# A change to a kernel

A Trainium2 kernel in Tile for eight cores. Each change is traced through the code before it is run; then its result is given, and at the end why.

## The inputs

From the reference program:

~~~python
D_MODEL = 2048
BATCH = 1
SEQ = 256
DEPTH = 1
CHUNK = 64
Q_BLOCK = 128
EPS = 1e-6
MIX_WIDTH = D_MODEL
N_GROUPS = 4
GROUP_WIDTH = MIX_WIDTH // N_GROUPS
CONV_WIDTH = 3
POOL_WINDOWS = (2, 4, 8, 16)
POOL_GROUP_DIM = GROUP_WIDTH // len(POOL_WINDOWS)
GLA_HEADS = 4
GLA_VALUE_DIM = GROUP_WIDTH // GLA_HEADS
GLA_KEY_DIM = GLA_VALUE_DIM // 2
GLA_RANK = 16
GLA_TAU = 16.0
FOX_HEADS = 4
FOX_HEAD_DIM = GROUP_WIDTH // FOX_HEADS
FOX_GATE_BIAS = 3.0
D_FF = -(-8 * D_MODEL // (3 * 256)) * 256
IN_SPLITS = (
    GROUP_WIDTH, GROUP_WIDTH, GROUP_WIDTH,
    GROUP_WIDTH,
    GLA_HEADS * GLA_KEY_DIM, GLA_HEADS * GLA_KEY_DIM, GROUP_WIDTH, GROUP_WIDTH, GLA_RANK,
    GROUP_WIDTH, GROUP_WIDTH, GROUP_WIDTH, FOX_HEADS,
)
IN_COLS = sum(IN_SPLITS)
kernel_name = 'hybrid_conv_pool_gla_fox_trunk'
_first_inputs = setup_float32
_narrow_inputs = setup_float32
~~~

The reference program's inputs, by name, type and shape, before any split over the cores:

~~~text
x: bfloat16 [1, 256, 2048]
norm_mix_g: bfloat16 [1, 2048]
w_in: bfloat16 [1, 2048, 5140]
conv_w: bfloat16 [1, 3, 1, 512]
pool_w: bfloat16 [1, 4, 128, 128]
pool_scale: bfloat16 [1, 512]
gla_w_decay: bfloat16 [1, 16, 256]
gla_b_decay: bfloat16 [1, 256]
gla_out_g: bfloat16 [1, 128]
fox_q_g: bfloat16 [1, 128]
fox_k_g: bfloat16 [1, 128]
fox_b_f: bfloat16 [1, 4]
w_out: bfloat16 [1, 2048, 2048]
norm_ffn_g: bfloat16 [1, 2048]
w_gate: bfloat16 [1, 2048, 5632]
w_up: bfloat16 [1, 2048, 5632]
w_down: bfloat16 [1, 5632, 2048]
~~~

## The kernel

This version passes the check below.

~~~python
import contextlib
import numpy as np
import ml_dtypes
from concourse import bass, mybir
BF = mybir.dt.bfloat16
F32 = mybir.dt.float32
U8 = mybir.dt.uint8
AF = mybir.ActivationFunctionType
OP = mybir.AluOpType
AX = mybir.AxisListType
EPS = 1e-6
ALL = ("core_a", "core_b", "hbm")
O_CB, O_CC, O_CH, O_PU = 0, 512, 1024, 1536
O_GQ, O_GK, O_GV, O_GG, O_GA = 2048, 2304, 2560, 3072, 3584
O_FQ, O_FK, O_FV, O_FF = 3600, 4112, 4624, 5136
def input_shard_spec():
    return {
        "w_out": (None, None, ALL),
        "w_gate": (None, None, ALL),
        "w_up": (None, None, ALL),
        "w_down": (None, None, ALL),
        "norm_ffn_g": (None, ALL),
    }
def _consts():
    t = np.arange(128)
    ident = np.eye(128, dtype=np.float32)
    tri = (t[:, None] <= t[None, :]).astype(np.float32)
    causal = np.where(t[None, :] <= t[:, None], 0.0, -1e30).astype(np.float32)
    cf = np.concatenate([ident, tri, causal], axis=1)
    band = np.zeros((128, 4, 384), np.float32)
    T = np.arange(256)
    for g, w in enumerate((2, 4, 8, 16)):
        full = ((T[:, None] <= T[None, :]) & (T[:, None] > T[None, :] - w)).astype(np.float32)
        full = full / np.minimum(T + 1, w)[None, :].astype(np.float32) - np.eye(256, dtype=np.float32)
        band[:, g, 0:256] = full[0:128, :]
        band[:, g, 256:384] = full[128:256, 128:256]
    ml = np.zeros((128, 384), np.uint8)
    mu = np.zeros((128, 256), np.uint8)
    S = np.arange(256)
    full_l = S[:, None] <= S[None, :]
    full_u = (S[:, None] > S[None, :]) & (S[:, None] // 64 == S[None, :] // 64)
    ml[:, 0:256] = full_l[0:128, :]
    ml[:, 256:384] = full_l[128:256, 128:256]
    mu[:, 0:128] = full_u[0:128, 0:128]
    mu[:, 128:256] = full_u[128:256, 128:256]
    return (
        cf,
        ident.astype(ml_dtypes.bfloat16),
        band.reshape(128, 4 * 384).astype(ml_dtypes.bfloat16),
        np.concatenate([ml, mu], axis=1),
    )
def kernel(tc, ins, outs):
    with tc.manual_schedule():
        _body(tc, ins, outs)
def _body(tc, ins, outs):
    nc = tc.nc
    out = outs[0]
    V, A, G, T, S = nc.vector, nc.scalar, nc.gpsimd, nc.tensor, nc.sync
    groups = [list(range(8))]
    pid = nc.partition_id()
    role = pid % 4
    pr = pid // 4
    cf_np, ib_np, band_np, msk_np = _consts()
    cf_d = nc.inline_tensor(cf_np, name="cf")
    ib_d = nc.inline_tensor(ib_np, name="ib")
    band_d = nc.inline_tensor(band_np, name="band")
    msk_d = nc.inline_tensor(msk_np, name="msk")
    SYNC = mybir.DependencyInfo(mybir.DependencyClass.Sync, mybir.DependencyReason.DATA)
    x = ins["x"][0]
    win = ins["w_in"][0].rearrange("(kt p) n -> p kt n", p=128)
    with contextlib.ExitStack() as es:
        P = es.enter_context(tc.tile_pool(name="sb", bufs=1))
        FT = es.enter_context(tc.tile_pool(name="ft", bufs=1))
        PS = es.enter_context(tc.tile_pool(name="ps", bufs=1, space=bass.MemoryType.PSUM))
        def mmt():
            return PS.tile([128, 512], F32, name="mm", tag="mm", bufs=6)
        def tpt(dt=BF):
            return PS.tile([128, 1024] if dt == BF else [128, 512], dt, name="tp", tag="tp", bufs=2)
        xs = P.tile([128, 16, 256], BF, name="xs")
        xg = P.tile([128, 16, 256], BF, name="xg")
        ysl = [P.tile([128, 2, 128], BF, name=f"ysl{b}") for b in range(2)]
        yall = [P.tile([128, 8, 256], BF, name=f"yall{b}") for b in range(2)]
        wo = P.tile([128, 16, 256], BF, name="wo")
        wgu = P.tile([128, 16, 1408], BF, name="wgu")
        wr = P.tile([128, 12288], BF, name="wr")
        wd = wr[:, 0:10240].rearrange("p (r t n) -> p r t n", r=8, t=5)
        wdt = wr[:, 10240:12288].rearrange("p (r n) -> p r n", r=8)
        xown = P.tile([128, 2, 256], BF, name="xown")
        gmix = P.tile([16, 128], BF, name="gmix")
        gm = P.tile([128, 16], F32, name="gm")
        gffn = P.tile([128, 2], BF, name="gffn")
        cf = P.tile([128, 384], F32, name="cf")
        identf, trif, causal = cf[:, 0:128], cf[:, 128:256], cf[:, 256:384]
        identb = P.tile([128, 128], BF, name="identb")
        t3 = P.tile([128, 384], BF, name="t3")
        cmask = P.tile([128, 384], F32, name="cmask")
        onesb = P.tile([128, 128], BF, name="onesb")
        onesf = P.tile([128, 128], F32, name="onesf")
        epst = P.tile([128, 1], F32, name="epst")
        rtok = P.tile([128, 2], F32, name="rtok")
        rb = P.tile([128, 256], F32, name="rb")
        rd = P.tile([128, 2, 128], F32, name="rd")
        junk = P.tile([128, 128], F32, name="junk")
        warm = P.tile([128, 512], BF, name="warm")
        wq_ = wr[:, 0:4096].rearrange("p (k n) -> p k n", k=16)
        wk_ = wr[:, 4096:8192].rearrange("p (k n) -> p k n", k=16)
        wv_ = wr[:, 8192:12288].rearrange("p (k n) -> p k n", k=16)
        w4_ = wgu[:, :, 448:704]
        w0 = P.tile([128, 16, 16], BF, name="w0")
        par = P.tile([128, 12], BF, name="par")
        bf_ = P.tile([128, 4], BF, name="bf_")
        wdec = P.tile([16, 128], BF, name="wdec")
        msk = P.tile([128, 640], U8, name="msk")
        bt = P.tile([128, 2, 384], BF, name="bt")
        pw = P.tile([128, 2, 128], BF, name="pw")
        bdec, og, qg, cw, psc = par[:, 0:1], par[:, 1:2], par[:, 2:4], par[:, 4:10].rearrange("p (a j) -> p a j", a=2), par[:, 10:12]
        A.dma_start(out=identb[:], in_=ib_d[:, :])
        for c in range(2):
            S.dma_start_transpose(out=xs[:, 8 * c : 8 * c + 8, :], in_=x[:, 1024 * c : 1024 * (c + 1)])
        b0, b1, b3 = role % 2, role // 2, role // 3
        def sel(r0, r1, r2, r3):
            e = b0 * (r1 - r0) + b1 * (r2 - r0) + b3 * (r3 - r2 - r1 + r0) + r0
            return e
        half = sel(128, 256, 256, 256)
        def wl(dst, base, n, mid=lambda: None):
            off = S.snap(base + pr * half).with_bounds(min_val=0, max_val=5140 - n)
            for a, b in ((0, 8), (8, 16)):
                S.dma_start(out=dst[:, a:b, :], in_=win[:, a:b, bass.ds(off, n)])
                if a == 0:
                    mid()
        wl(
            wq_,
            sel(O_GQ, O_CC, O_PU, O_FQ),
            256,
            lambda: S.dma_start(out=w0[:], in_=win[:, :, bass.ds(S.snap(sel(O_GA, 5124, 5124, 5124)).with_bounds(min_val=0, max_val=5124), 16)]),
        )
        wl(wk_, sel(O_GK, O_CH, O_PU, O_FK), 256)
        vb = S.snap(sel(O_GV, O_CB, O_PU, O_FV) + pr * 256).with_bounds(min_val=0, max_val=4884)
        for a, b in ((0, 8), (8, 16)):
            S.dma_start(out=wv_[:, a:b, :], in_=win[:, a:b, bass.ds(vb, 256)])
        G.memset(warm[:], 0.0)
        G.dma_start(out=gmix[:], in_=ins["norm_mix_g"][0].rearrange("(k p) -> k p", p=128))
        G.dma_start(out=cf[:], in_=cf_d[:, :])
        G.memset(onesf[:], 1.0)
        G.memset(epst[:], EPS)
        G.memset(onesb[:], 1.0)
        G.memset(t3[:, 256:384], 1.0)
        G.memset(cmask[:, 128:256], 0.0)
        G.dma_start(out=bdec, in_=ins["gla_b_decay"][0][bass.ds(pr * 128, 128)].unsqueeze(1))
        G.dma_start(out=wdec[:], in_=ins["gla_w_decay"][0][:, bass.ds(pr * 128, 128)])
        G.dma_start(out=qg[:, 0:1], in_=ins["fox_q_g"][0].unsqueeze(1))
        G.dma_start(out=bf_[:], in_=ins["fox_b_f"][0].partition_broadcast(128))
        G.dma_start(out=qg[:, 1:2], in_=ins["fox_k_g"][0].unsqueeze(1))
        G.dma_start(out=msk[:], in_=msk_d[:, :])
        G.dma_start(out=og, in_=ins["gla_out_g"][0].unsqueeze(1))
        for i in range(2):
            G.tensor_copy(t3[:, 128 * i : 128 * i + 128], trif)
            G.tensor_copy(cmask[:, 256 * i : 256 * i + 128], causal)
        def heat(n, w=512, pw_=None):
            pw_ = mmt() if pw_ is None else pw_
            for _ in range(n):
                T.matmul(pw_[:, 0:w], lhsT=warm[:, 0:128], rhs=warm[:, 0:w], start=True, stop=True)
        def rsq(o, i, scale, tmp):
            A.activation(tmp, i, AF.Ln, bias=epst[0 : tmp.shape[0]], scale=scale)
            A.activation(o, tmp, AF.Exp, scale=-0.5)
        sst = P.tile([128, 2], F32, name="sst")
        tln = P.tile([128, 2], F32, name="tln")
        def prep_rd():
            for b in range(2):
                V.tensor_scalar(rd[:, b, :], identf, rtok[:, b : b + 1], None, OP.mult)
        def prep_rb():
            pb = tpt(F32)
            for b in range(2):
                T.matmul(pb[:, 128 * b : 128 * b + 128], lhsT=onesf[:], rhs=rd[:, b, :], start=True, stop=True)
            V.tensor_copy(rb[:], pb[:, 0:256])
        def prep():
            A.preload_act_table_set("natural_log_exp_and_others")
            gps = tpt()
            T.transpose(gps[:, 0:16], gmix[:], identb[0:16, 0:16])
            V.tensor_copy(gm[:], gps[:, 0:16])
            pgr = [mmt(), mmt()]
            for kt in range(16):
                if kt == 8:
                    heat(1)
                for b in range(2):
                    xb = xs[:, kt, 128 * b : 128 * b + 128]
                    T.matmul(pgr[b][:, 0:128], lhsT=xb, rhs=xb, start=(kt == 0), stop=(kt == 15))
                if kt % 3 == 2:
                    A.activation(xg[:, kt, :], xs[:, kt, :], AF.Copy, scale=gm[:, kt : kt + 1])
                else:
                    V.tensor_scalar(xg[:, kt, :], xs[:, kt, :], gm[:, kt : kt + 1], None, OP.mult)
            heat(3)
            for b in range(2):
                V.scalar_tensor_tensor(junk[:], pgr[b][:, 0:128], 1.0, identf, OP.mult, OP.mult, accum_out=sst[:, b : b + 1])
            rsq(rtok[:], sst[:], 1.0 / 2048, tln[:])
        rb2 = rb[:].unsqueeze(1).broadcast_to([128, 2, 256])
        def v2(ps):
            return ps[:].rearrange("p (a t) -> p a t", a=2)
        def zT(ps, off, w, c0, n):
            for kt in range(16):
                T.matmul(ps[0:n, off : off + 256], lhsT=w[:, kt, c0 : c0 + n], rhs=xg[:, kt, :], start=(kt == 0), stop=(kt == 15))
        def zN(ps, off, w, n, b):
            for kt in range(16):
                T.matmul(ps[:, off : off + n], lhsT=xg[:, kt, 128 * b : 128 * b + 128], rhs=w[:, kt, 0:n], start=(kt == 0), stop=(kt == 15))
        def mm_k(ps, w, j, k0, k1):
            for kt in range(k0, k1):
                T.matmul(ps[:, 0:256], lhsT=w[:, kt, 128 * j : 128 * j + 128], rhs=xg[:, kt, :], start=(kt == 0), stop=(kt == 15))
        def gla(p, W):
            sc = W.tile([128, 2, 384], BF, name="sc")
            V.memset(sc[:], 0.0)
            S.dma_start(out=w4_[:, 0:8, :], in_=win[:, 0:8, bass.ds(p * 256 + O_GG, 256)])
            S.dma_start(out=w4_[:, 8:16, :], in_=win[:, 8:16, bass.ds(p * 256 + O_GG, 256)])
            prep()
            wa, wq, wk, wg, wv = w0, wq_, wk_, w4_, wv_
            bdf = W.tile([128, 1], F32, name="bdf")
            pq = mmt()
            mm_k(pq, wq, 0, 0, 8)
            pa = mmt()
            for b in range(2):
                zN(pa, 16 * b, wa, 16, b)
            an = W.tile([128, 2, 16], BF, name="an")
            for b in range(2):
                V.tensor_scalar(an[:, b, :], pa[:, 16 * b : 16 * b + 16], rtok[:, b : b + 1], None, OP.mult)
            prep_rd()
            V.tensor_copy(bdf[:], bdec)
            pat = tpt()
            for b in range(2):
                T.transpose(pat[0:16, 128 * b : 128 * b + 128], an[:, b, :], identb[:])
            aT = W.tile([16, 256], BF, name="aT")
            V.tensor_copy(aT[:], pat[0:16, 0:256])
            prep_rb()
            pl = mmt()
            T.matmul(pl[:, 0:256], lhsT=wdec[:], rhs=aT[:], start=True, stop=True)
            mm_k(pq, wq, 0, 8, 16)
            pk = mmt()
            mm_k(pk, wk, 0, 0, 16)
            ab = W.tile([128, 256], F32, name="ab")
            A.activation(ab[:], pl[:, 0:256], AF.Abs, bias=bdf[:])
            A.activation(ab[:], ab[:], AF.Exp, scale=-1.0)
            A.activation(ab[:], ab[:], AF.Ln, bias=onesf[:, 0:1])
            la = W.tile([128, 256], F32, name="la")
            V.tensor_scalar(la[:], pl[:, 0:256], bdf[:], 0.0, OP.add, OP.min)
            V.tensor_tensor(la[:], la[:], ab[:], OP.subtract)
            C = W.tile([128, 256], F32, name="C")
            V.tensor_tensor_scan(C[:], onesf[:, 0:1].broadcast_to([128, 256]), la[:], 0.0, OP.mult, OP.add)
            C4 = C[:].rearrange("p (n t) -> p n t", n=4)
            D = W.tile([128, 256], F32, name="D")
            D4 = D[:].rearrange("p (n t) -> p n t", n=4)
            V.tensor_tensor(D4, C4, C4[:, :, 31:32].broadcast_to([128, 4, 64]), OP.subtract)
            V.tensor_scalar(D[:], D[:], 1360.0, -1360.0, OP.min, OP.max)
            mid = W.tile([128, 4], F32, name="mid")
            V.tensor_scalar(mid[:].unsqueeze(2), C4[:, :, 31:32], 1.0 / 16, None, OP.mult)
            Ep = W.tile([128, 256], BF, name="Ep")
            En = W.tile([128, 256], BF, name="En")
            EX = W.tile([128, 4, 128], BF, name="EX")
            A.activation(EX[:, 0, 0:64], C[:, 0:64], AF.Exp, scale=-1.0 / 16, bias=mid[:, 1:2])
            A.activation(EX[:, 1, :], C[:, 0:128], AF.Exp, scale=-1.0 / 16, bias=mid[:, 2:3])
            A.activation(EX[:, 2, :], C[:, 0:128], AF.Exp, scale=-1.0 / 16, bias=mid[:, 3:4])
            A.activation(EX[:, 3, 0:64], C[:, 128:192], AF.Exp, scale=-1.0 / 16, bias=mid[:, 3:4])
            A.activation(En[:], D[:], AF.Exp, scale=-1.0 / 16)
            A.activation(Ep[:], D[:], AF.Exp, scale=1.0 / 16)
            qT = W.tile([128, 256], BF, name="qT")
            kT = W.tile([128, 256], BF, name="kT")
            V.scalar_tensor_tensor(qT[:], pq[:, 0:256], 0.125, rb[:], OP.mult, OP.mult)
            V.tensor_copy(EX[:, 0, 64:128], En[:, 64:128])
            V.tensor_copy(EX[:, 3, 64:128], En[:, 192:256])
            V.tensor_tensor(kT[:], pk[:, 0:256], rb[:], OP.mult)
            QL = W.tile([128, 256], BF, name="QL")
            QU = W.tile([128, 256], BF, name="QU")
            KL = W.tile([128, 256], BF, name="KL")
            KU = W.tile([128, 256], BF, name="KU")
            KX = W.tile([128, 4, 128], BF, name="KX")
            V.tensor_tensor(QL[:], qT[:], Ep[:], OP.mult)
            V.tensor_tensor(KL[:], kT[:], En[:], OP.mult)
            V.tensor_tensor(KX[:, 0:3, :], EX[:, 0:3, :], kT[:, 0:128].unsqueeze(1).broadcast_to([128, 3, 128]), OP.mult)
            V.tensor_tensor(KX[:, 3, :], EX[:, 3, :], kT[:, 128:256], OP.mult)
            V.tensor_tensor(QU[:], qT[:], En[:], OP.mult)
            V.tensor_tensor(KU[:], kT[:], Ep[:], OP.mult)
            vt = W.tile([128, 2, 256], BF, name="vt")
            pv = [mmt(), mmt()]
            def vm(b, k0, k1):
                for kt in range(k0, k1):
                    T.matmul(pv[b][:, 0:256], lhsT=xg[:, kt, 128 * b : 128 * b + 128], rhs=wv[:, kt, :], start=(kt == 0), stop=(kt == 15))
            vm(0, 0, 8)
            vm(1, 0, 8)
            vm(0, 8, 16)
            pss = [mmt(), mmt()]
            pus = [tpt(F32), tpt(F32)]
            for h in range(2):
                r0, r1 = 64 * h, 64 * h + 64
                ps = pss[h]
                T.matmul(ps[:, 0:64], lhsT=KL[r0:r1, 0:128], rhs=QL[r0:r1, 0:64], start=True, stop=True)
                T.matmul(ps[:, 64:128], lhsT=KX[r0:r1, 0, :], rhs=QL[r0:r1, 64:128], start=True, stop=True)
                T.matmul(ps[:, 128:192], lhsT=KX[r0:r1, 1, :], rhs=QL[r0:r1, 128:192], start=True, stop=True)
                T.matmul(ps[:, 192:256], lhsT=KX[r0:r1, 2, :], rhs=QL[r0:r1, 192:256], start=True, stop=True)
                T.matmul(ps[:, 256:320], lhsT=KL[r0:r1, 128:256], rhs=QL[r0:r1, 128:192], start=True, stop=True)
                T.matmul(ps[:, 320:384], lhsT=KX[r0:r1, 3, :], rhs=QL[r0:r1, 192:256], start=True, stop=True)
            for h in range(2):
                r0, r1 = 64 * h, 64 * h + 64
                for b in range(2):
                    T.matmul(pus[h][:, 128 * b : 128 * b + 128], lhsT=KU[r0:r1, 128 * b : 128 * b + 128], rhs=QU[r0:r1, 128 * b : 128 * b + 128], start=True, stop=True)
            for h in range(2):
                V.copy_predicated(sc[:, h, :], msk[:, 0:384], pss[h][:, 0:384])
            for h in range(2):
                V.copy_predicated(sc[:, h, 0:128], msk[:, 384:512], pus[h][:, 0:128])
                V.copy_predicated(sc[:, h, 256:384], msk[:, 512:640], pus[h][:, 128:256])
            vm(1, 8, 16)
            V.tensor_scalar(vt[:, 0, :], pv[0][:, 0:256], rtok[:, 0:1], None, OP.mult)
            A.activation(vt[:, 1, :], pv[1][:, 0:256], AF.Copy, scale=rtok[:, 1:2])
            pg = [mmt(), mmt()]
            mm_k(pg[0], wg, 0, 0, 8)
            sq = W.tile([128, 2, 256], BF, name="sq")
            rs = W.tile([128, 2, 256], F32, name="rs")
            og_ = W.tile([128, 2, 256], F32, name="og_")
            po = mmt()
            for b in range(2):
                for h in range(2):
                    d = po[:, 256 * b + 128 * h : 256 * b + 128 * h + 128]
                    T.matmul(d, lhsT=vt[:, 0, 128 * h : 128 * h + 128], rhs=sc[:, h, 128 * b : 128 * b + 128], start=True, stop=(b == 0))
                    if b:
                        T.matmul(d, lhsT=vt[:, 1, 128 * h : 128 * h + 128], rhs=sc[:, h, 256:384], start=False, stop=True)
            A.activation(sq[:].rearrange("p b f -> p (b f)"), po[:], AF.Square)
            mm_k(pg[1], wg, 1, 0, 5)
            pn = tpt(F32)
            T.matmul(pn[:], lhsT=onesb[:], rhs=sq[:].rearrange("p b f -> p (b f)"), start=True, stop=True)
            rsf = rs[:].rearrange("p b f -> p (b f)")
            rsq(rsf, pn[:], 1.0 / 128, rsf)
            A.preload_act_table_set("silu_and_others")
            V.scalar_tensor_tensor(og_[:].rearrange("p b f -> p (b f)"), po[:], og, rsf, OP.mult, OP.mult)
            mm_k(pg[1], wg, 1, 5, 8)
            mm_k(pg[0], wg, 0, 8, 16)
            mm_k(pg[1], wg, 1, 8, 16)
            gz = W.tile([128, 2, 256], F32, name="gz")
            sg = W.tile([128, 2, 256], F32, name="sg")
            for j in range(2):
                V.tensor_tensor(gz[:, j, :], pg[j][:, 0:256], rb[:], OP.mult)
                A.activation(sg[:, j, :], gz[:, j, :], AF.Silu)
            for j in range(2):
                for b in range(2):
                    V.tensor_tensor(ysl[b][:, j, :], og_[:, b, 128 * j : 128 * j + 128], sg[:, j, 128 * b : 128 * b + 128], OP.mult)
        def fox(p, W):
            prep()
            wf, wq, wk, wv = w0[:, :, 12:16], wq_, wk_, wv_
            sq = [[W.tile([128, 256], BF, name=f"sq{i}{j}") for j in range(2)] for i in range(2)]
            rs = [[W.tile([128, 256], F32, name=f"rs{i}{j}") for j in range(2)] for i in range(2)]
            zn = [[W.tile([128, 256], BF, name=f"zn{i}{j}") for j in range(2)] for i in range(2)]
            def vm_k(ps, b, k0, k1):
                for kt in range(k0, k1):
                    T.matmul(ps[:, 0:256], lhsT=xg[:, kt, 128 * b : 128 * b + 128], rhs=wv[:, kt, :], start=(kt == 0), stop=(kt == 15))
            def nsq(i, j):
                A.activation(sq[i][j][:], pz[i][j][:, 0:256], AF.Square)
            def nh(i, j):
                pn = tpt(F32)
                T.matmul(pn[:, 0:256], lhsT=onesb[:], rhs=ed[:], start=True, stop=False)
                T.matmul(pn[:, 0:256], lhsT=onesb[:], rhs=sq[i][j][:], start=False, stop=True)
                A.activation(rs[i][j][:], pn[:, 0:256], AF.Ln, scale=1.0 / 128)
                A.activation(rs[i][j][:], rs[i][j][:], AF.Exp, scale=-0.5)
            def nz(i, j):
                V.scalar_tensor_tensor(zn[i][j][:], pz[i][j][:, 0:256], qg[:, i : i + 1], rs[i][j][:], OP.mult, OP.mult)
            lfb = [[W.tile([128, 2, 128], BF, name=f"lfb{h}{i}") for i in range(2)] for h in range(2)]
            def fbias(h):
                pl = mmt()
                for i in range(2):
                    T.matmul(pl[:, 0:384], lhsT=lfb[h][i][:, 0, :], rhs=t3[:], start=(i == 0), stop=False)
                    T.matmul(pl[:, 256:384], lhsT=lfb[h][i][:, 1, :], rhs=t3[:, 0:128], start=False, stop=False)
                return pl
            def logits(h, pl):
                T.matmul(pl[:, 0:128], lhsT=zn[0][h][:, 0:128], rhs=zn[1][h][:, 0:128], start=False, stop=False)
                T.matmul(pl[:, 128:384], lhsT=zn[0][h][:, 128:256], rhs=zn[1][h][:, :], start=False, stop=True)
            l = [W.tile([128, 384], F32, name=f"l{h}") for h in range(2)]
            mx = [W.tile([128, 2], F32, name=f"mx{h}") for h in range(2)]
            sm = [W.tile([128, 2], F32, name=f"sm{h}") for h in range(2)]
            e = [W.tile([128, 384], F32, name=f"e{h}") for h in range(2)]
            pb = [W.tile([128, 384], BF, name=f"pb{h}") for h in range(2)]
            pT = [W.tile([128, 384], BF, name=f"pT{h}") for h in range(2)]
            def softl(h, pl):
                V.scalar_tensor_tensor(l[h][:], pl[:, 0:384], 128.0**-0.5, cmask[:], OP.mult, OP.add)
            def softmax(h):
                V.tensor_reduce(mx[h][:, 1:2], l[h][:, 128:384], AX.X, OP.max, negate=True)
                A.activation(e[h][:, 128:384], l[h][:, 128:384], AF.Exp, bias=mx[h][:, 1:2], accum_out=sm[h][:, 1:2])
                V.tensor_reduce(mx[h][:, 0:1], l[h][:, 0:128], AX.X, OP.max, negate=True)
                A.activation(e[h][:, 0:128], l[h][:, 0:128], AF.Exp, bias=mx[h][:, 0:1], accum_out=sm[h][:, 0:1])
            def softnorm(h):
                V.reciprocal(sm[h][:], sm[h][:])
                V.tensor_scalar(pb[h][:, 0:128], e[h][:, 0:128], sm[h][:, 0:1], None, OP.mult)
                V.tensor_scalar(pb[h][:, 128:384], e[h][:, 128:384], sm[h][:, 1:2], None, OP.mult)
            def ptrans(h):
                pt = tpt()
                for i in range(3):
                    T.transpose(pt[:, 128 * i : 128 * i + 128], pb[h][:, 128 * i : 128 * i + 128], identb[:])
                A.copy(pT[h][:], pt[:, 0:384])
            pz = [[None, None], [None, None]]
            pz[0] = [mmt(), mmt()]
            for j in range(2):
                mm_k(pz[0][j], wq, j, 0, 8)
            pf = mmt()
            for b in range(2):
                zN(pf, 4 * b, wf, 4, b)
            mt = W.tile([128, 2], F32, name="mt")
            V.tensor_scalar(mt[:], sst[:], 128.0 * EPS / 2048, 128.0 * EPS * EPS, OP.mult, OP.add)
            ed = W.tile([128, 256], BF, name="ed")
            for b in range(2):
                V.tensor_scalar(ed[:, 128 * b : 128 * b + 128], identb[:], mt[:, b : b + 1], None, OP.mult)
            for j in range(2):
                mm_k(pz[0][j], wq, j, 8, 16)
            fz = W.tile([128, 2, 4], F32, name="fz")
            for b in range(2):
                V.scalar_tensor_tensor(fz[:, b, :], pf[:, 4 * b : 4 * b + 4], rtok[:, b : b + 1], bf_[:], OP.mult, OP.add)
            fl = W.tile([128, 2, 4], F32, name="fl")
            A.activation(fl[:], fz[:], AF.Abs)
            A.activation(fl[:], fl[:], AF.Exp, scale=-1.0)
            A.activation(fl[:], fl[:], AF.Ln, bias=onesf[:, 0:1])
            V.scalar_tensor_tensor(fl[:], fz[:], 0.0, fl[:], OP.min, OP.subtract)
            fsel = W.tile([128, 2, 2], F32, name="fsel")
            V.tensor_scalar(fsel[:], fl[:, :, bass.ds(p * 2, 2)], -(128.0**0.5), None, OP.mult)
            fhi = W.tile([128, 2, 2], BF, name="fhi")
            flo = W.tile([128, 2, 2], F32, name="flo")
            V.tensor_copy(fhi[:], fsel[:])
            V.tensor_tensor(flo[:], fsel[:], fhi[:], OP.subtract)
            for h in range(2):
                for i, f in enumerate((fhi, flo)):
                    V.tensor_copy(lfb[h][i][:], f[:, :, h : h + 1].broadcast_to([128, 2, 128]))
            nsq(0, 0)
            nsq(0, 1)
            pz[1] = [mmt(), mmt()]
            mm_k(pz[1][0], wk, 0, 0, 8)
            nh(0, 0)
            nz(0, 0)
            mm_k(pz[1][1], wk, 1, 0, 8)
            nh(0, 1)
            nz(0, 1)
            pls = [fbias(0), fbias(1)]
            mm_k(pz[1][0], wk, 0, 8, 16)
            nsq(1, 0)
            mm_k(pz[1][1], wk, 1, 8, 13)
            nh(1, 0)
            nz(1, 0)
            mm_k(pz[1][1], wk, 1, 13, 16)
            nsq(1, 1)
            vt = W.tile([128, 2, 256], BF, name="fvt")
            pv = [mmt(), mmt()]
            vm_k(pv[0], 0, 0, 2)
            vm_k(pv[0], 0, 2, 4)
            nh(1, 1)
            logits(0, pls[0])
            softl(0, pls[0])
            nz(1, 1)
            vm_k(pv[0], 0, 4, 10)
            logits(1, pls[1])
            softmax(0)
            softl(1, pls[1])
            softmax(1)
            softnorm(0)
            vm_k(pv[0], 0, 10, 16)
            A.activation(vt[:, 0, :], pv[0][:, 0:256], AF.Copy, scale=rtok[:, 0:1])
            vm_k(pv[1], 1, 0, 8)
            ptrans(0)
            softnorm(1)
            vm_k(pv[1], 1, 8, 16)
            V.tensor_scalar(vt[:, 1, :], pv[1][:, 0:256], rtok[:, 1:2], None, OP.mult)
            py = [mmt(), mmt()]
            ptrans(1)
            for h in range(2):
                for b in range(2):
                    d = py[b][:, 128 * h : 128 * h + 128]
                    T.matmul(d, lhsT=vt[:, 0, 128 * h : 128 * h + 128], rhs=pT[h][:, 128 * b : 128 * b + 128], start=True, stop=(b == 0))
                    if b:
                        T.matmul(d, lhsT=vt[:, 1, 128 * h : 128 * h + 128], rhs=pT[h][:, 256:384], start=False, stop=True)
            V.tensor_copy(ysl[0][:].rearrange("p a t -> p (a t)"), py[0][:, 0:256])
            A.copy(ysl[1][:].rearrange("p a t -> p (a t)"), py[1][:, 0:256])
        def conv(p, W):
            for j in range(3):
                S.dma_start(out=cw[:, :, j], in_=ins["conv_w"][0][j, 0, bass.ds(p * 256, 256)].rearrange("(a p) -> p a", p=128))
            prep()
            prep_rd()
            wc, wh, wb = wq_, wk_, wv_
            zs = []
            for i, w in enumerate((wc, wh, wb)):
                pz = mmt()
                for j in range(2):
                    zT(pz, 256 * j, w, 128 * j, 128)
                if i == 0:
                    prep_rb()
                z = W.tile([128, 2, 256], F32, name=f"cz{i}")
                V.tensor_tensor(z[:], v2(pz), rb2, OP.mult)
                zs.append(z)
                if i == 1:
                    u = W.tile([128, 2, 258], F32, name="u")
                    V.memset(u[:, :, 0:2], 0.0)
                    V.tensor_tensor(u[:, :, 2:258], zs[0][:], zs[1][:], OP.mult)
                    cv = W.tile([128, 2, 256], F32, name="cv")
                    for a in range(2):
                        V.tensor_scalar(cv[:, a, :], u[:, a, 2:258], cw[:, a, 2:3], None, OP.mult)
                        V.scalar_tensor_tensor(cv[:, a, :], u[:, a, 1:257], cw[:, a, 1:2], cv[:, a, :], OP.mult, OP.add)
                        V.scalar_tensor_tensor(cv[:, a, :], u[:, a, 0:256], cw[:, a, 0:1], cv[:, a, :], OP.mult, OP.add)
            for b in range(2):
                tk = slice(128 * b, 128 * b + 128)
                V.tensor_tensor(ysl[b][:], zs[2][:, :, tk], cv[:, :, tk], OP.mult)
        def pool(p, W):
            S.dma_start(out=bt[:], in_=band_d[:, :].rearrange("p (g t) -> p g t", g=4)[:, bass.ds(p * 2, 2), :])
            S.dma_start(out=pw[:], in_=ins["pool_w"][0][bass.ds(p * 2, 2)].rearrange("g c d -> c g d"))
            S.dma_start(out=psc, in_=ins["pool_scale"][0][bass.ds(p * 256, 256)].rearrange("(a p) -> p a", p=128))
            prep()
            wp = wq_
            pz = mmt()
            put = W.tile([128, 2, 256], BF, name="put")
            for b in range(2):
                zN(pz, 256 * b, wp, 256, b)
                V.tensor_scalar(put[:, b, :], pz[:, 256 * b : 256 * b + 256], rtok[:, b : b + 1], None, OP.mult)
            pd = mmt()
            for g in range(2):
                T.matmul(pd[:, 256 * g : 256 * g + 256], lhsT=put[:, 0, 128 * g : 128 * g + 128], rhs=bt[:, g, 0:256], start=True, stop=False)
                T.matmul(pd[:, 256 * g + 128 : 256 * g + 256], lhsT=put[:, 1, 128 * g : 128 * g + 128], rhs=bt[:, g, 256:384], start=False, stop=True)
            dT = W.tile([128, 512], BF, name="dT")
            A.copy(dT[:], pd[:])
            py = mmt()
            for g in range(2):
                T.matmul(py[:, 256 * g : 256 * g + 256], lhsT=pw[:, g, :], rhs=dT[:, 256 * g : 256 * g + 256], start=True, stop=True)
            for b in range(2):
                for g in range(2):
                    V.tensor_scalar(ysl[b][:, g, :], py[:, 256 * g + 128 * b : 256 * g + 128 * b + 128], psc[:, g : g + 1], None, OP.mult)
        bodies = (gla, conv, pool, fox)
        for arm in tc.Switch({e.engine: role for e in (T, V, A, S)}, n=4):
            with tc.tile_pool(name=f"wk{arm}", bufs=1) as W:
                bodies[arm](pr, W)
        wgv = ins["w_gate"][0].rearrange("(kt p) n -> p kt n", p=128)
        wuv = ins["w_up"][0].rearrange("(kt p) n -> p kt n", p=128)
        wdv = ins["w_down"][0].rearrange("(r q) n -> r q n", r=8)
        def gl_(a, b, k0, k1):
            return S.dma_start(out=wgu[:, k0:k1, a:b], in_=wgv[:, k0:k1, a:b])
        def ul_(a, b, k0, k1):
            o = 768 + a if a < 640 else 704
            return S.dma_start(out=wgu[:, k0:k1, o : o + b - a], in_=wuv[:, k0:k1, a:b])
        def dl_(r):
            return S.dma_start(out=wd[:, r, :, :], in_=wdv[r, 0:640, :].rearrange("(t p) n -> p t n", p=128))
        def gated(fs):
            n = G.nop()
            for f in fs:
                tc.add_manual_dep(f().ins, n.ins.name, SYNC)
        S.dma_start(out=wo[:], in_=ins["w_out"][0].rearrange("(kt p) n -> p kt n", p=128))
        S.dma_start(out=xown[:], in_=x[:, bass.ds(pid * 256, 256)].rearrange("(b p) d -> p b d", p=128))
        S.dma_start(out=gffn[:], in_=ins["norm_ffn_g"][0].rearrange("(a p) -> p a", p=128))
        gl_(0, 256, 0, 8)
        gl_(0, 256, 8, 16)
        ul_(0, 256, 0, 8)
        hallt = P.tile([128, 2, 8, 256], BF, name="hall")
        hall = [hallt[:, b] for b in range(2)]
        hida = P.tile([128, 5, 8, 256], BF, name="hida")
        hidt = P.tile([128, 8, 128], BF, name="hidt")
        sall = P.tile([8, 256], F32, name="sall")
        oall = [P.tile([128, 8, n], BF, name=f"oall{n}{i}") for i, n in enumerate((256, 128, 64, 64))]
        h32 = [P.tile([128, 256], F32, name=f"h32{b}") for b in range(2)]
        htok = P.tile([128, 2, 256], F32, name="htok")
        hg = [P.tile([128, 2, 128], BF, name=f"hg{b}") for b in range(2)]
        hsq = P.tile([128, 2, 256], BF, name="hsq")
        srow = P.tile([1, 256], F32, name="srow")
        r2 = P.tile([128, 256], F32, name="r2")
        shared = [yall[0][:], yall[1][:], hallt[:], hida[:], hidt[:], sall[:]] + [o[:] for o in oall]
        with tc.collective(replica_groups=groups, shared_outs=shared, sems=15) as cc:
            sm = list(cc.sems)
            incs = [cc.remote_dma_broadcast_einops(yall[b][:], ysl[b][:].rearrange("p a f -> p (a f)"), remote_sem=sm[b], repeat="R p f -> S p R f") for b in range(2)]
            gated([lambda: ul_(0, 256, 8, 16), lambda: gl_(256, 704, 0, 4)])
            A.preload_act_table_set("natural_log_exp_and_others")
            ktof = (8, 0, 4, 12)
            phs = []
            hinc = []
            pw_ = mmt()
            T.matmul(pw_[:, 0:256], lhsT=warm[:, 0:128], rhs=wgu[:, 15, 0:256], start=True, stop=True)
            heat(8, pw_=pw_)
            for b in range(2):
                cc.wait_inc(sm[b], incs[b], acquire=[yall[b][:]])
                ph = mmt()
                phs.append(ph)
                for ct in range(2):
                    d = ph[:, 128 * ct : 128 * ct + 128]
                    T.matmul(d, lhsT=xown[:, b, 128 * ct : 128 * ct + 128], rhs=identb[:], start=True, stop=False)
                    for r in range(8):
                        for j in range(2):
                            kt = ktof[r % 4] + 2 * (r // 4) + j
                            T.matmul(d, lhsT=wo[:, kt, 128 * ct : 128 * ct + 128], rhs=yall[b][:, r, 128 * j : 128 * j + 128], start=False, stop=(r == 7 and j == 1))
                for ct in range(2):
                    V.tensor_scalar(hg[b][:, ct, :], ph[:, 128 * ct : 128 * ct + 128], gffn[:, ct : ct + 1], None, OP.mult)
                hinc.append(cc.remote_dma_broadcast_einops(hall[b], hg[b][:].rearrange("p a f -> p (a f)"), remote_sem=sm[2 + b], repeat="R p f -> S p R f"))
                A.activation(hsq[:, b, :], ph[:, 0:256], AF.Square)
                V.tensor_copy(h32[b][:], ph[:, 0:256])
            def gu(pg, t, b, up):
                c = 128 * t + (768 if up else 0)
                o = 256 if up else 0
                for kt in range(16):
                    tk = slice(128 * (kt % 2), 128 * (kt % 2) + 128)
                    if b is None:
                        d, r_ = pg[:, o : o + 256].rearrange("p (b f) -> p b f", b=2), hallt[:, :, kt // 2, tk]
                    else:
                        d, r_ = pg[:, o + 128 * b : o + 128 * b + 128], hallt[:, b, kt // 2, tk]
                    T.matmul(d, lhsT=wgu[:, kt, c : c + 128], rhs=r_, start=(kt == 0), stop=(kt == 15))
            def stats():
                pss = mmt()
                for b in range(2):
                    for ct in range(2):
                        T.matmul(pss[0:1, 128 * b : 128 * b + 128], lhsT=onesb[:, 0:1], rhs=hsq[:, b, 128 * ct : 128 * ct + 128], start=(ct == 0), stop=(ct == 1))
                V.tensor_copy(srow[:], pss[0:1, 0:256])
                return cc.remote_dma_broadcast_einops(sall[:], srow[:], remote_sem=sm[4], repeat="R p f -> S (R p) f")
            def restok():
                pht = mmt()
                for b in range(2):
                    for ct in range(2):
                        T.transpose(pht[:, 256 * b + 128 * ct : 256 * b + 128 * ct + 128], h32[b][:, 128 * ct : 128 * ct + 128], identf)
                V.tensor_copy(htok[:].rearrange("p b f -> p (b f)"), pht[:])
            for t in range(6):
                pg = mmt()
                if t == 0:
                    for b in range(2):
                        cc.wait_inc(sm[2 + b], hinc[b], acquire=[hall[b]])
                        gu(pg, t, b, False)
                        gu(pg, t, b, True)
                        if b == 0:
                            sinc = stats()
                            gated(
                                [lambda: gl_(256, 704, 4, 8), lambda: gl_(256, 704, 8, 12), lambda: gl_(256, 704, 12, 16), lambda: ul_(256, 640, 0, 4), lambda: ul_(256, 640, 4, 8), lambda: ul_(256, 640, 8, 12), lambda: ul_(256, 640, 12, 16), lambda: ul_(640, 704, 0, 16)]
                                + [lambda r=r: dl_(r) for r in range(8)]
                                + [lambda i=i: S.dma_start(out=wdt[64 * i : 64 * i + 64], in_=wdv[:, 640:704, :].rearrange("r p n -> p r n")) for i in range(2)]
                            )
                    cc.wait_inc(sm[4], sinc, acquire=[sall[:]])
                    pst = mmt()
                    T.matmul(pst[:, 0:256], lhsT=onesf[0:8, :], rhs=sall[:], start=True, stop=True)
                    rsq(r2[:], pst[:, 0:256], 1.0 / 2048, r2[:])
                    A.preload_act_table_set("silu_and_others")
                else:
                    gu(pg, t, None, False)
                    if t < 5:
                        gu(pg, t, None, True)
                if t < 5:
                    n, pgt, put = 128, pg[:, 0:256], pg[:, 256:512]
                else:
                    n, pgt, put = 64, pg[0:64, 0:256], pg[64:128, 0:256]
                gt = FT.tile([128, 256], F32, name="gt", bufs=2)
                ut = FT.tile([128, 256], F32, name="ut", bufs=2)
                V.tensor_tensor(gt[0:n], pgt, r2[0:n], OP.mult)
                A.activation(gt[0:n], gt[0:n], AF.Silu)
                V.tensor_tensor(ut[0:n], put, r2[128 - n : 128] if t == 5 else r2[:], OP.mult)
                hd = FT.tile([128, 256], BF, name=f"hd{t}")
                if t < 5:
                    V.tensor_tensor(hd[:], gt[:], ut[:], OP.mult)
                else:
                    for b in range(2):
                        V.tensor_tensor(hd[64 * b : 64 * b + 64, 0:128], gt[0:64, 128 * b : 128 * b + 128], ut[0:64, 128 * b : 128 * b + 128], OP.mult)
                dst = hida[:, t, :, :] if t < 5 else hidt[:]
                inc = cc.remote_dma_broadcast_einops(dst, hd[:] if t < 5 else hd[:, 0:128], remote_sem=sm[5 + t], repeat="R p f -> S p R f")
                cc.wait_inc(sm[5 + t], inc, acquire=[dst])
                if t == 1:
                    restok()
            pieces = ((0, 0, 256), (1, 0, 128), (1, 128, 192), (1, 192, 256))
            pos = [mmt() for _ in pieces]
            def down(i, t, r, start, stop):
                b, c0, c1 = pieces[i]
                if t < 5:
                    l_, r_ = hida[:, t, r, 128 * b : 128 * b + 128], wd[:, r, t, c0:c1]
                else:
                    l_, r_ = hidt[64 * b : 64 * b + 64, r, :], wdt[64 * b : 64 * b + 64, r, c0:c1]
                T.matmul(pos[i][:, 0 : c1 - c0], lhsT=l_, rhs=r_, start=start, stop=stop)
            for i, (b, c0, c1) in enumerate(pieces):
                n = c1 - c0
                po = pos[i]
                for t in range(5):
                    for r in range(8):
                        down(i, t, r, i == 0 and t == 0 and r == 0, i > 0 and t == 4 and r == 7)
                if i == 0:
                    for r in range(8):
                        down(0, 5, r, False, r == 7)
                        for k in range(1, len(pieces)):
                            down(k, 5, r, r == 0, False)
                osb = FT.tile([128, n], BF, name=f"osb{i}")
                V.tensor_tensor(osb[:], po[:, 0:n], htok[:, b, c0:c1], OP.add)
                inc = cc.remote_dma_broadcast_einops(oall[i][:], osb[:], remote_sem=sm[11 + i], repeat="R p f -> S p R f")
                cc.wait_inc(sm[11 + i], inc, acquire=[oall[i][:]])
                S.dma_start(out=out[0, 128 * b : 128 * b + 128, :].rearrange("t (r f) -> t r f", r=8)[:, :, c0:c1], in_=oall[i][:])
~~~

## The check

Each version is built for the chip and then run in the instruction-level simulator with its race detector on. The run must end, and the outputs must be finite and agree with the reference within bounds. A version can fail by a data race, a semaphore race, a deadlock, NaN or inf, wrong values, a read of memory that it has not written, or a refusal by the build. The simulator fills memory that was never written with NaN and refuses most reads of bytes that still belong to an earlier tile. Tile gives a tile its slot at its first write; tiles of one tag take their slots in the order in which the code first writes them, while other ready work may be reordered; a deadlock over slots is found when the kernel is built.

## Change 1, to the kernel above

~~~diff
--- before.py
+++ after.py
@@ -83,9 +83,8 @@
         wo = P.tile([128, 16, 256], BF, name="wo")
         wgu = P.tile([128, 16, 1408], BF, name="wgu")
         wr = P.tile([128, 12288], BF, name="wr")
-        wd = wr[:, 0:10240].rearrange("p (r t n) -> p r t n", r=8, t=5)
+        wd = wr[:, 0:10240].rearrange("p (t r n) -> p t r n", r=8, t=5)
         wdt = wr[:, 10240:12288].rearrange("p (r n) -> p r n", r=8)
-        xown = P.tile([128, 2, 256], BF, name="xown")
         gmix = P.tile([16, 128], BF, name="gmix")
         gm = P.tile([128, 16], F32, name="gm")
         gffn = P.tile([128, 2], BF, name="gffn")
@@ -526,29 +525,36 @@
         wgv = ins["w_gate"][0].rearrange("(kt p) n -> p kt n", p=128)
         wuv = ins["w_up"][0].rearrange("(kt p) n -> p kt n", p=128)
         wdv = ins["w_down"][0].rearrange("(r q) n -> r q n", r=8)
-        def gl_(a, b, k0, k1):
-            return S.dma_start(out=wgu[:, k0:k1, a:b], in_=wgv[:, k0:k1, a:b])
-        def ul_(a, b, k0, k1):
-            o = 768 + a if a < 640 else 704
-            return S.dma_start(out=wgu[:, k0:k1, o : o + b - a], in_=wuv[:, k0:k1, a:b])
-        def dl_(r):
-            return S.dma_start(out=wd[:, r, :, :], in_=wdv[r, 0:640, :].rearrange("(t p) n -> p t n", p=128))
+        def gu_(src, o, a, b, k0, k1):
+            return S.dma_start(out=wgu[:, k0:k1, o : o + b - a], in_=src[:, k0:k1, a:b])
+        def gA(k0, k1):
+            return gu_(wgv, 0, 0, 320, k0, k1)
+        def uB(k0, k1):
+            return gu_(wuv, 320, 256, 704, k0, k1)
+        def gB(k0, k1):
+            return gu_(wgv, 768, 320, 704, k0, k1)
+        def uA(k0, k1):
+            return gu_(wuv, 1152, 0, 256, k0, k1)
+        frow = (0, 128, 320, 448, 576)
+        gcol = (0, 128, 768, 896, 1024, 256)
+        ucol = (1152, 1280, 384, 512, 640)
+        def dl_(t):
+            return S.dma_start(out=wd[:, t, :, :], in_=wdv[:, frow[t] : frow[t] + 128, :].rearrange("r p n -> p r n"))
         def gated(fs):
             n = G.nop()
             for f in fs:
                 tc.add_manual_dep(f().ins, n.ins.name, SYNC)
         S.dma_start(out=wo[:], in_=ins["w_out"][0].rearrange("(kt p) n -> p kt n", p=128))
-        S.dma_start(out=xown[:], in_=x[:, bass.ds(pid * 256, 256)].rearrange("(b p) d -> p b d", p=128))
         S.dma_start(out=gffn[:], in_=ins["norm_ffn_g"][0].rearrange("(a p) -> p a", p=128))
-        gl_(0, 256, 0, 8)
-        gl_(0, 256, 8, 16)
-        ul_(0, 256, 0, 8)
+        gA(0, 8)
+        gA(8, 16)
+        uA(0, 8)
         hallt = P.tile([128, 2, 8, 256], BF, name="hall")
         hall = [hallt[:, b] for b in range(2)]
         hida = P.tile([128, 5, 8, 256], BF, name="hida")
         hidt = P.tile([128, 8, 128], BF, name="hidt")
         sall = P.tile([8, 256], F32, name="sall")
-        oall = [P.tile([128, 8, n], BF, name=f"oall{n}{i}") for i, n in enumerate((256, 128, 64, 64))]
+        oall = [P.tile([128, 8, n], BF, name=f"oall{n}{i}") for i, n in enumerate((256, 256))]
         h32 = [P.tile([128, 256], F32, name=f"h32{b}") for b in range(2)]
         htok = P.tile([128, 2, 256], F32, name="htok")
         hg = [P.tile([128, 2, 128], BF, name=f"hg{b}") for b in range(2)]
@@ -556,13 +562,14 @@
         srow = P.tile([1, 256], F32, name="srow")
         r2 = P.tile([128, 256], F32, name="r2")
         shared = [yall[0][:], yall[1][:], hallt[:], hida[:], hidt[:], sall[:]] + [o[:] for o in oall]
-        with tc.collective(replica_groups=groups, shared_outs=shared, sems=15) as cc:
+        with tc.collective(replica_groups=groups, shared_outs=shared, sems=13) as cc:
             sm = list(cc.sems)
             incs = [cc.remote_dma_broadcast_einops(yall[b][:], ysl[b][:].rearrange("p a f -> p (a f)"), remote_sem=sm[b], repeat="R p f -> S p R f") for b in range(2)]
-            gated([lambda: ul_(0, 256, 8, 16), lambda: gl_(256, 704, 0, 4)])
+            gated([lambda: uA(8, 16)])
             A.preload_act_table_set("natural_log_exp_and_others")
             ktof = (8, 0, 4, 12)
             phs = []
+            xo = pid * 2
             hinc = []
             pw_ = mmt()
             T.matmul(pw_[:, 0:256], lhsT=warm[:, 0:128], rhs=wgu[:, 15, 0:256], start=True, stop=True)
@@ -573,7 +580,7 @@
                 phs.append(ph)
                 for ct in range(2):
                     d = ph[:, 128 * ct : 128 * ct + 128]
-                    T.matmul(d, lhsT=xown[:, b, 128 * ct : 128 * ct + 128], rhs=identb[:], start=True, stop=False)
+                    T.matmul(d, lhsT=identb[:], rhs=xs[:, bass.ds(xo + ct, 1), 128 * b : 128 * b + 128], start=True, stop=False)
                     for r in range(8):
                         for j in range(2):
                             kt = ktof[r % 4] + 2 * (r // 4) + j
@@ -584,7 +591,7 @@
                 A.activation(hsq[:, b, :], ph[:, 0:256], AF.Square)
                 V.tensor_copy(h32[b][:], ph[:, 0:256])
             def gu(pg, t, b, up):
-                c = 128 * t + (768 if up else 0)
+                c = ucol[t] if up else gcol[t]
                 o = 256 if up else 0
                 for kt in range(16):
                     tk = slice(128 * (kt % 2), 128 * (kt % 2) + 128)
@@ -612,14 +619,14 @@
                     for b in range(2):
                         cc.wait_inc(sm[2 + b], hinc[b], acquire=[hall[b]])
                         gu(pg, t, b, False)
-                        gu(pg, t, b, True)
                         if b == 0:
                             sinc = stats()
                             gated(
-                                [lambda: gl_(256, 704, 4, 8), lambda: gl_(256, 704, 8, 12), lambda: gl_(256, 704, 12, 16), lambda: ul_(256, 640, 0, 4), lambda: ul_(256, 640, 4, 8), lambda: ul_(256, 640, 8, 12), lambda: ul_(256, 640, 12, 16), lambda: ul_(640, 704, 0, 16)]
-                                + [lambda r=r: dl_(r) for r in range(8)]
-                                + [lambda i=i: S.dma_start(out=wdt[64 * i : 64 * i + 64], in_=wdv[:, 640:704, :].rearrange("r p n -> p r n")) for i in range(2)]
+                                [lambda f=f, k=k: f(k, k + 4) for f in (gB, uB) for k in (0, 4, 8, 12)]
+                                + [lambda t=t: dl_(t) for t in range(5)]
+                                + [lambda i=i: S.dma_start(out=wdt[64 * i : 64 * i + 64], in_=wdv[:, 256:320, :].rearrange("r p n -> p r n")) for i in range(2)]
                             )
+                        gu(pg, t, b, True)
                     cc.wait_inc(sm[4], sinc, acquire=[sall[:]])
                     pst = mmt()
                     T.matmul(pst[:, 0:256], lhsT=onesf[0:8, :], rhs=sall[:], start=True, stop=True)
@@ -654,10 +661,11 @@
             def down(i, t, r, start, stop):
                 b, c0, c1 = pieces[i]
                 if t < 5:
-                    l_, r_ = hida[:, t, r, 128 * b : 128 * b + 128], wd[:, r, t, c0:c1]
+                    l_, r_ = hida[:, t, r, 128 * b : 128 * b + 128], wd[:, t, r, c0:c1]
                 else:
                     l_, r_ = hidt[64 * b : 64 * b + 64, r, :], wdt[64 * b : 64 * b + 64, r, c0:c1]
                 T.matmul(pos[i][:, 0 : c1 - c0], lhsT=l_, rhs=r_, start=start, stop=stop)
+            oinc = []
             for i, (b, c0, c1) in enumerate(pieces):
                 n = c1 - c0
                 po = pos[i]
@@ -671,6 +679,8 @@
                             down(k, 5, r, r == 0, False)
                 osb = FT.tile([128, n], BF, name=f"osb{i}")
                 V.tensor_tensor(osb[:], po[:, 0:n], htok[:, b, c0:c1], OP.add)
-                inc = cc.remote_dma_broadcast_einops(oall[i][:], osb[:], remote_sem=sm[11 + i], repeat="R p f -> S p R f")
-                cc.wait_inc(sm[11 + i], inc, acquire=[oall[i][:]])
-                S.dma_start(out=out[0, 128 * b : 128 * b + 128, :].rearrange("t (r f) -> t r f", r=8)[:, :, c0:c1], in_=oall[i][:])
+                oinc.append(cc.remote_dma_broadcast_einops(oall[b][:, :, c0:c1], osb[:], remote_sem=sm[11 + b], repeat="R p f -> S p R f"))
+                if c1 == 256:
+                    cc.wait_inc(sm[11 + b], sum(oinc), acquire=[oall[b][:]])
+                    S.dma_start(out=out[0, 128 * b : 128 * b + 128, :].rearrange("t (r f) -> t r f", r=8), in_=oall[b][:])
+                    oinc = []
~~~

### Trace

**Step 1. The hunks.**
- `wd` becomes `(t r n)`, same 10240 elements of `wr`. The tile `xown` goes.
- `gl_`/`ul_` become `gA`, `uB`, `gB`, `uA` with tables `frow`, `gcol`, `ucol`. `dl_` now goes by `t`. The `xown` load goes.
- `oall` becomes two `[128, 8, 256]` tiles. `sems` drops from 15 to 13.
- The first gate holds only `uA(8, 16)`. `xo = pid * 2` is new.
- The residual matmul takes `lhsT=identb[:]` and a register-indexed `xs`.
- `gu` takes its column from the tables.
- In trip t = 0, `stats()` and the second gate precede the up half for b = 0. The list of loads is new, and `wdt` reads rows 256:320.
- `down` indexes `wd[:, t, r, ...]`.
- The output broadcasts go to slices of `oall[b]`, with one wait per `b`.

**Step 2. The columns of `wgu`.** D_FF is 22 · 256 = 5632, so a core holds 704 columns. `gA` puts gate 0..319 at 0..319. `uB` puts up 256..703 at 320..767. `gB` puts gate 320..703 at 768..1151. `uA` puts up 0..255 at 1152..1407. These tile 1408 without gap or overlap. Do the tables agree?
- t = 0: gate 0, up 1152, both feature 0.
- t = 1: gate 128, up 1280, both feature 128.
- t = 2: gate 768 is feature 320; up 384 is 256 + 64 = 320.
- t = 3: 896 and 512, both feature 448.
- t = 4: 1024 and 640, both feature 576, ending at 704.
- t = 5: `gcol[5]` = 256 covers columns 256..383, which are gate 256..319 then up 256..319. That gives gate on PSUM partitions 0..63 and up on 64..127, as `pg[0:64]` and `pg[64:128]` read them. `ucol` has five entries, but `if t < 5:` guards the up call.

**Step 3. Down weights.** `frow` = (0, 128, 320, 448, 576) matches the feature starts of t = 0..4, and `wdv[:, 256:320, :]` matches t = 5. `dl_(4)` reads rows 576..703 of 704. Both sides have shape [128, 8, 256]. `down` at t = 2, r = 3 reads `wd[:, 2, 3, c0:c1]`, which holds rows 320..447 of rank 3; `hida[:, 2, 3]` holds those same features from rank 3. The layouts agree.

**Step 4. Are the weights loaded before use, and is any live alias overwritten?** `w4_` is columns 448:704. The early `gA` and `uA` loads write 0..319 and 1152..1407, which miss it. `uB` overlaps it, but is issued after the Switch, against reads that Tile tracks on tile `wgu`. `rhs=wgu[:, 15, 0:256]` needs k = 15, written by `gA(8, 16)`. The up half at t = 0 needs all sixteen k rows of `uA`: `uA(0, 8)` comes early, `uA(8, 16)` in the first gate. `gB` and `uB` are called for k = 0, 4, 8, 12 before t = 2. The defaults in `lambda f=f, k=k: f(k, k + 4)` bind each pair, and `gated` calls with no arguments. All writers precede their readers in the code.

**Step 5. Can the moved gate form a cycle?** The nop is on GpSimd after the broadcast of `srow`, which needs `pss`, which needs `hsq` of both b. `hsq` was written by ScalarE in the earlier loop from `ph`. None of it needs the up half or a gated load. Even if a coarse overlap made the up matmul wait for `gB`, those loads wait on the nop and on earlier work, not on the up half. No cycle appears. The first-write order in tag `mm` stays `pg`, `pss`, `pst`, since the gate half for b = 0 still writes `pg` first.

**Step 6. Bank flags around the move.** `pg` at t = 0 closes each group at kt = 15 before the next opens in that bank; `stats` writes another bank. A later start clears bits but not data, as the Trainium skill's PSUM page states, so finished sums stay.

**Step 7. The residual.** The transposing loads give `xs[p, k, t]` = x[t, 128k + p]. Core pid owns columns 256·pid onward, so k = 2·pid + ct: 0 and 1 on core 0, 6 and 7 on core 3, 14 and 15 on core 7. Index 15 is the last of 16. Identity transposed times `xs` is [column, token], the orientation the old matmul produced. `xs` is written only by the two opening loads; the norm scaling goes to `xg`. Both operands are bf16 in SBUF from partition 0, output fp32 in PSUM, legal for TensorE.

Does the register form build? `pid` already feeds TensorE through `role` in the Switch, and `fl[:, :, bass.ds(p * 2, 2)]` already indexes SBUF by register on VectorE. The operand is [128, 1, 128] against a [128, 128] destination: 128 free elements each. Whether the builder compares rank is not in the printed lines; this remains a small open risk.

**Step 8. Semaphores.** Indices used: 0, 1, 2, 3, 4, then 5..10 for t = 0..5, then 11 and 12. That is 13, the new count.

Trips of the last loop: i = 0 has b = 0, c1 = 256, so it waits on `sm[11]` for one increment and clears `oinc`. i = 1 (c1 = 128) and i = 2 (c1 = 192) only append. i = 3 waits on `sm[12]` for the sum of three. Could a mix of increments meet that wait early? The DMA page of the Trainium skill warns about partial counts when transfers share a semaphore. Here the only wait asks for the complete total, so it passes only after all three from every core have posted. No intermediate wait exists.

**Step 9. Destinations.** The pieces for b = 1 cover columns 0:128, 128:192 and 192:256 of each rank row, disjoint and complete. Slices have shape [128, 8, n], the shape the old tiles had. `osb{i}` has a name per piece, so no source is reused. `acquire=[oall[b][:]]` covers all three before the store, whose two sides are [128, 8, 256]. The slices interleave within a partition; a bounding-range tracker could add ordering among the sends, but no send depends on the wait. `oall[1]` is in `shared`, as before.

**Step 10. Space.** `oall` totals 512 columns before and after, and `xown` frees 1 KiB per partition.

**Step 11. Weighing.** No fault was found. The riskiest new access is the register-indexed `xs` operand on TensorE, closed for data by the two opening transposes and the bound 2·7 + 1 = 15; its build legality rests on matching element counts. Second is the shared `sm[12]`, closed by `sum(oinc)`. The forecast is a pass, with a builder refusal as the main alternative.

Verdict before the run: it passes the check (chance of passing: 77 in 100).

### Result

The version passed the check.

## Why change 1 passed

A near version read memory that it had not written, or went out of bounds:

~~~text
concourse.bass_interp.WorkerFailure: Worker process crashed during simulation: 1 (exit code 1), 2 (exit code 1), 3 (exit code 1), 4 (exit code 1), 5 (exit code 1), 6 (exit code 1), 7 (exit code 1), 8 (exit code 1)
Worker 1 raised RuntimeError: Attempt to read data for sbuf tensor wgu_119 (id: 13) accessed memory that's uninitialized
(The other workers' errors are in this exception's `raised`, and on stderr.)
~~~

From that version to this one:

~~~diff
--- before.py
+++ after.py
@@ -623,5 +623,5 @@
                             sinc = stats()
                             gated(
-                                [lambda k=k: f(k, k + 4) for f in (gB, uB) for k in (0, 4, 8, 12)]
+                                [lambda f=f, k=k: f(k, k + 4) for f in (gB, uB) for k in (0, 4, 8, 12)]
                                 + [lambda t=t: dl_(t) for t in range(5)]
                                 + [lambda i=i: S.dma_start(out=wdt[64 * i : 64 * i + 64], in_=wdv[:, 256:320, :].rearrange("r p n -> p r n")) for i in range(2)]
~~~

The eight deferred loads in the second gate were the easiest place to break. `gated` calls each lambda only after the list is built, and a Python closure reads a loop variable when it is called. `[lambda f=f, k=k: f(k, k + 4) for f in (gB, uB) for k in (0, 4, 8, 12)]` fixes both names per element, so `gB` and `uB` each run for k = 0, 4, 8, 12.

The near version wrote `lambda k=k: f(k, k + 4)`. All eight calls then found the last `f`, `uB`: columns 320..767 were loaded twice and `gB` never ran. Nothing else writes columns 768..1151 of `wgu`, since `w4_` is only 448:704. Its message names `wgu_119` as uninitialized. The first such read is likely gate trip t = 2, `gcol[2]` = 768, as t = 0 and t = 1 read only columns 0..255 and 1152..1407. The message gives no column. The rule is Python's own, shown by the code; the memory check is the message's.

The residual also holds: `xs` column `pid * 2 + ct` ends at 15 of 16, and `sum(oinc)` covers all three sends into `oall[1]`.

On a chip. No chip run of this version is shown, and a pass in the simulator leaves that open.

The trace in hindsight. The forecast was right. Step 4 decided it: "bind each pair" is exactly what the near version lacked, and the step sets the loads by `gA`, `uA`, `gB` and `uB` before their readers.

Step 8 speaks of a wait that "passes"; `cc.wait_inc` by default holds no engine. It is the store reading `oall[b]`, named in `acquire=`, that waits for the total, so the conclusion stands. Step 5 places the nop after the broadcast on GpSimd, which rests on code not printed.

The pass settles step 7's doubt whether the register-indexed `[128, 1, 128]` operand builds. Step 9's possible extra ordering among the sends caused no failure in the run.

To carry over. When loads are put in a list of lambdas and called later, check that every loop variable the body uses is bound as a default, then confirm that each column range of the buffer has a call that really writes it.
